# A change to a kernel

A Trainium2 kernel in raw Bass. Each change is traced through the code before it is run; then its result is given, and at the end why.

## The inputs

From the reference program:

~~~python
D_MODEL = 1024
BATCH = 1
SEQ = 256
DEPTH = 2
DEC_BATCH = 1
DEC_SEQ = 1024
PAST_LEN = 128
HEAD_DIM = 64
D_MIX = D_MODEL
ATT_WIDTH = D_MIX // 4
ATT_HEADS = ATT_WIDTH // HEAD_DIM
ATT_KV_HEADS = ATT_HEADS // 2
ATT_GROUP = ATT_HEADS // ATT_KV_HEADS
WINDOW = 128
BLOCK = 128
REL_BUCKETS = 32
REL_MAX_DIST = 128
SSD_WIDTH = D_MIX // 2
SSD_HEADS = SSD_WIDTH // HEAD_DIM
SSD_STATE = 64
SSD_GROUPS = 2
SSD_CONV = 5
SSD_CHUNK = 128
SSD_CONV_DIM = SSD_WIDTH + 2 * SSD_GROUPS * SSD_STATE
MLSTM_WIDTH = D_MIX // 4
MLSTM_HEADS = MLSTM_WIDTH // HEAD_DIM
MLSTM_CHUNK = 128
N_EXPERTS = 16
EC_CAPACITY = 2
EXPERT_FF = D_MODEL // 2
RMS_EPS = 1e-6
IN_SPLITS = (ATT_WIDTH, ATT_KV_HEADS * HEAD_DIM, ATT_KV_HEADS * HEAD_DIM,
             SSD_WIDTH, SSD_CONV_DIM, 2 * SSD_HEADS,
             MLSTM_WIDTH, MLSTM_WIDTH, MLSTM_WIDTH, MLSTM_WIDTH, 2 * MLSTM_HEADS, 2 * MLSTM_HEADS)
D_IN = sum(IN_SPLITS)
kernel_name = 'hybrid_bidir_attn_ssd_mlstm_ec_moe'
~~~

The reference program's inputs, by name, type and shape:

~~~text
x_prompt: float32 [1, 256, 1024]
x_sample: float32 [1, 1024, 1024]
mix_norm: float32 [2, 1024]
w_in: float32 [2, 1024, 2848]
attn_q_norm: float32 [2, 64]
attn_k_norm: float32 [2, 64]
attn_sink: float32 [2, 4]
rel_bias: float32 [32, 4]
ssd_conv_w: float32 [2, 5, 768]
ssd_conv_b: float32 [2, 768]
ssd_dt_bias: float32 [2, 2, 8]
ssd_a_log: float32 [2, 2, 8]
ssd_d: float32 [2, 8]
ssd_norm: float32 [2, 512]
mlstm_i_bias: float32 [2, 2, 4]
mlstm_f_bias: float32 [2, 2, 4]
mlstm_norm: float32 [2, 256]
w_out: float32 [2, 1024, 1024]
ffn_norm: float32 [2, 1024]
router: float32 [2, 1024, 16]
w_gate: float32 [2, 16, 1024, 512]
w_up: float32 [2, 16, 1024, 512]
w_down: float32 [2, 16, 512, 1024]
~~~

## The kernel

This version passes the check below. Parts that the changes do not touch are left out, as marked.

~~~python
import concourse.bass as bass
from concourse import mybir
from contextlib import ExitStack
import numpy as np
DEPTH, D = 2, 1024
SEQS = (256, 1024)
T = sum(SEQS)
P = 128
NC = T // P
NP = SEQS[0] // P
KD = D // P
HD = 64
SH, MH, AH = 8, 4, 4
# ... lines 14 to 19 left out
NEG = -1e30
# ... lines 21 to 30 left out
SLICES = [("xbc", 1024), ("xbc", 1280), ("xbc", 1536), ("z", 512), ("z", 768), ("qk", 1808), ("qk", 2064),
          ("v", 2320), ("o", 2576), ("att", 0), ("att", 256)]
GROUPS = [(0, 512), (512, 512), (1024, 256)]
UNITS = []
# ... lines 35 to 40 left out
U_XBC, U_Z, U_QK, U_VO, U_ATT = 0, 18, 38, 50, 70
# ... lines 42 to 56 left out
STEPS = [i for i in range(NC) if has_next(i)]
# ... lines 58 to 67 left out
def program(nc, wi, wo, wga, wup, wdn, par, cst, onehot, xp, xs_in, yp, ys, btab, h2p, h2s, flip):
# ... lines 69 to 72 left out
    with ctx:
# ... lines 74 to 76 left out
        MID = sb("MID", 2 * NC * 512 + 2 * 1284 + 2 * NC * 256 + 5120 + NC * 516)
        RING = sb("RING", 2 * KD * 256)
        SCR = sb("SCR", 4096)
        TMP = sb("TMP", 1536)
        cstt = sb("cstt", NCST)
        part = sb("part", NPAR)
        bias = sb("bias", AH * 384)
        small = sb("small", 1980)
        idxs = sb("idxs", E, U32)
        idxg = sb("idxg", NQ, U32)
        idxp = sb("idxp", E, U32)
# ... lines 88 to 93 stand in the diff
            o += n
            return MID[:, o - n:o]
# ... lines 96 to 104 left out
        qk_at = o
        QK = take(5120).rearrange("p (f t) -> p f t", f=4)
# ... lines 107 to 112 stand in the diff
        PREVM = MID[:, pv_at:pv_at + 2 * NC * 130].rearrange("p (d c h e) -> p d c h e", d=2, c=NC, h=2)
        QT = MID[:, bc_at:bc_at + 2 * T].rearrange("p (j t) -> p j t", j=2)
        WO = MID[:, pv_at:pv_at + KD * D].rearrange("p (k n) -> p k n", k=KD)
# ... lines 116 to 121 left out
        DM = SCR[:, :].rearrange("p (b d n) -> p b d n", b=2, d=2)
# ... lines 123 to 126 left out
        DMM = SCR[:, 0:2048].rearrange("p (b d h t) -> p b d h t", b=2, d=2, h=MH)
        KT = RING[:, 0:T]
        PSC = [SCR[:, 1536 * b:1536 * (b + 1)].rearrange("p (h k) -> p h k", h=AH) for b in range(2)]
        ident, tri = cstt[:, 0:P], [cstt[:, P:2 * P], cstt[:, 2 * P:3 * P]]
        ones1 = cstt[:, 3 * P:3 * P + 1]
        bia = bias[:, :].rearrange("p (h k) -> p h k", h=AH)
        EW = [MID[:, j * 12288:(j + 1) * 12288] for j in range(2)]
# ... lines 134 to 166 left out
        def tiny(n, parts=P):
            nonlocal small_at
            small_at += n
            return small[0:parts, small_at - n:small_at]
# ... lines 171 to 186 left out
        AL = per(tiny(NC * 24), 12)
        CS = per(tiny(NC * 24), 12)
        ECS = per(tiny(NC * 24), 12)
        WS = per(tiny(NC * 16), 8)
        DECG = per(tiny(NC * 8), 4)
        U = per(tiny(NC * 8), 4)
        MCOL = per(tiny(NC * 8), 4)
        SC = per(tiny(NC * 8), 4)
        EML = per(tiny(NC * 8), 4)
        WM = per(tiny(NC * 8), 4)
        SOLD = tiny(NC * 4).rearrange("p (d c n) -> p d c n", d=2, c=NC)
        NEGA = tiny(16)
        MPREV = tiny(2 * NC, 4).rearrange("p (d c) -> p d c", d=2)
# ... lines 200 to 206 stand in the diff
        assert small_at <= 1980, small_at
        def sem(name):
# ... lines 209 to 212 left out
        def layer_sem(name):
            layer_sems.append(sem(name))
            return layer_sems[-1]
# ... lines 216 to 239 left out
        xbc_made = layer_sem("xbc_made")
        xs_kept = layer_sem("xs_kept")
# ... lines 242 to 248 stand in the diff
        xsd_made = layer_sem("xsd_made")
        y_squared = layer_sem("y_squared")
# ... lines 251 to 260 stand in the diff
        a_squared = layer_sem("a_squared")
        a_rooted = layer_sem("a_rooted")
# ... lines 263 to 271 left out
        act_chain = layer_sem("act_chain")
# ... lines 273 to 293 left out
        md_exp = layer_sem("md_exp")
# ... lines 295 to 307 left out
        dve_chain = layer_sem("dve_chain")
# ... lines 309 to 314 left out
        urow_made = layer_sem("urow_made")
        rows_read = layer_sem("rows_read")
        rows_made = layer_sem("rows_made")
# ... lines 318 to 324 stand in the diff
        kt_turned = layer_sem("kt_turned")
# ... lines 326 to 332 stand in the diff
        a_turned = layer_sem("a_turned")
        a_normed = layer_sem("a_normed")
# ... lines 335 to 353 left out
        with nc.Block() as block:
            @block.sync
            def _(sp):
                sp.dma_start(cstt[:, :], cst[:, :]).then_inc(setup, 16)
                sp.dma_start(SCR[0:33, 0:NREL + AH], onehot[:, :]).then_inc(setup, 16)
                sp.dma_start(HT[:, 0:P], flip[:, :]).then_inc(setup, 16)
                sp.dma_start(yp[:, :], xp[:, :]).then_inc(x_copied[0], 16)
                sp.wait_ge(setup, 50)
                sp.dma_start(btab[:, 0:NREL], SCR[0:AH, 1024:1024 + NREL]).then_inc(setup, 16)
                sp.dma_start(ys[0:256, :], xs_in[0:256, :]).then_inc(x_copied[1], 16)
                sp.wait_ge(setup, 66)
                sp.dma_start(HT[:, P:P + AH * 384].rearrange("p (h k) -> p h k", h=AH),
                             bass.AP(tensor=btab.tensor, offset=0, ap=[[1, P], [512, AH], [1, 384]])).then_inc(setup, 16)
                for j in range(1, SEQS[1] // 256):
                    rows = slice(256 * j, 256 * (j + 1))
                    sp.dma_start(ys[rows, :], xs_in[rows, :]).then_inc(x_copied[1 + j], 16)
                sp.wait_ge(setup, 82)
# ... lines 371 to 387 left out
            def link(ins, to=own):
                n[to.num] = n.get(to.num, 0) + 1
                ins.then_inc(to, 1)
                eng.wait_ge(to, n[to.num])
# ... lines 392 to 394 left out
        with nc.Fori(0, DEPTH) as layer:
          with nc.Block() as block:
            @block.sync
            def _(sp):
                def load_parameters():
                    sp.dma_start(part[:, :], par[bass.ds(layer * P, P), :]).then_inc(par_loaded, 16)
# ... lines 401 to 408 left out
                def ring_load(i):
                    if i >= 2:
                        sp.wait_ge(slice_used, i - 1)
                    c0 = SLICES[i][1]
                    sp.dma_start(ring[i % 2], wi[bass.ds(layer * D, D), c0:c0 + 256]
                                 .rearrange("(k p) n -> p k n", p=P)).then_inc([ring_loaded0, ring_loaded1][i % 2], 16)
                def expert_load(e):
                    if e >= 2:
                        sp.wait_ge(gu_made, KF * (e - 1))
                    for dst, src in ((EG, wga), (EU, wup)):
                        sp.dma_start(dst[e % 2], src[bass.ds(layer * (E * D) + e * D, D), :]
                                     .rearrange("(k p) n -> p k n", p=P)).then_inc([ew_loaded0, ew_loaded1][e % 2], 16)
                    if e >= 2:
                        sp.wait_ge(down_part, 3 * (e - 1))
                    sp.dma_start(ED[e % 2], wdn[bass.ds(layer * (E * FF) + e * FF, FF), :]
                                 .rearrange("(k p) n -> p k n", p=P)).then_inc([ed_loaded0, ed_loaded1][e % 2], 16)
                for c in range(NC):
                    if c >= 4:
                        sp.wait_ge(ht_made, 2 * (c - 3))
                    if c % 2 == 0:
                        sp.wait_ge(x_copied[c // 2], 16)
                    sp.dma_start(XN[c % 4], x_rows(c)).then_inc(x_loaded[c % 4], 16)
                    if c == 1:
# ... lines 432 to 439 stand in the diff
                for c in range(2):
                    sp.dma_start(XO[c], x_rows(ORDER[c])).then_inc([xo_loaded0, xo_loaded1][c], 16)
                for c in range(NC):
                    sp.wait_ge(op_added, 2 * c + 2)
                    sp.dma_start(x_rows(ORDER[c]), XO[c % 2]).then_inc(x_stored[c % 2], 16)
                    sp.wait_ge(n2_scaled, c + 1)
                    sp.dma_start(h2_rows(ORDER[c]), H2[c % 2]).then_inc(h2_stored[c % 2], 16)
                    if c + 2 < NC:
                        sp.wait_ge(x_stored[c % 2], 16 * (c // 2 + 1))
                        sp.dma_start(XO[c % 2], x_rows(ORDER[c + 2])).then_inc([xo_loaded0, xo_loaded1][c % 2], 16)
                    if c == NC - 2:
                        sp.wait_ge(yt_made, 2 * NC)
                        expert_load(0)
                sp.wait_ge(op_made, 2 * NC)
# ... lines 454 to 456 left out
            def _(pool):
# ... lines 458 to 474 left out
                for n, i in enumerate(STEPS):
                    if n >= 2:
                        pool.wait_ge(state_made, n - 1)
                    for d in range(2):
                        c = scan_chunk(d, i)
                        link(pool.tensor_tensor(DXS[:, n % 2, d, :].rearrange("p (h e) -> p h e", h=SH),
# ... lines 481 to 487 stand in the diff
                                            pattern=[[0, SH], [sgn, P]], channel_multiplier=-sgn), d_masked)
                ssd_mask(0, 0)
                ssd_mask(0, 1)
                for c in range(NC + 1):
                    if c < NC:
                        if c >= 1:
                            pool.wait_ge(y_gated, c)
                        link(pool.tensor_tensor(TMP[:, 0:512].rearrange("p (h e) -> p h e", h=SH),
                                                XS[:, c, :].rearrange("p (h e) -> p h e", h=SH),
                                                pr("dskip").unsqueeze(2).to_broadcast([P, SH, HD]), ALU.mult), xsd_made)
                    if c >= 1:
                        pool.wait_ge(y_squared, c)
# ... lines 500 to 502 left out
                        ssd_mask(c + 1, 1)
# ... lines 504 to 513 stand in the diff
                    rroot(QKS[:, c, :], QKS[:, c, :], 6, 1.0 / HD, EPS, a_rooted)
                ml_mask(0, 0)
                ml_mask(0, 1)
                for c in range(NC + 1):
# ... lines 518 to 520 left out
                    if c >= 1:
                        pool.wait_ge(h_summed, c)
                        rroot(rsb, ssb, MH, 4.0 / HD, 4 * EPS, h_rooted)
                    if c >= 1:
                        attn_root(c - 1)
                for c in range(QK_FIRST, NC):
                    pool.wait_ge(a_turned, c - 1)
                    n = QKN[c % 2]
                    link(pool.tensor_tensor(n[:, 0:256].rearrange("p (j g e) -> p g j e", j=2, g=2),
                                            Z[:, c, 0:256].rearrange("p (g j e) -> p g j e", j=2, g=2),
                                            QKS[:, c, 0:4].rearrange("p (g j) -> p g j", g=2).unsqueeze(3).to_broadcast([P, 2, 2, HD]),
                                            ALU.mult))
                    link(pool.tensor_tensor(n[:, 256:384].rearrange("p (h e) -> p h e", h=2),
                                            Z[:, c, 256:384].rearrange("p (h e) -> p h e", h=2),
                                            QKS[:, c, 4:6].unsqueeze(2).to_broadcast([P, 2, HD]), ALU.mult), a_normed_late)
# ... lines 536 to 571 left out
            def _(act):
# ... lines 573 to 583 left out
                link(act.activation(NEGA, pr("alog"), ACT.Exp), softplus_exp)
                act.wait_ge(softplus_in, 1)
                link(act.activation(SPE, SPE, ACT.Exp, scale=-1.0), softplus_exp)
                def evac(u):
                    sl, kind, f, g = UNITS[u]
                    act.wait_ge(proj_made, u + 1)
                    src = ps[:, u % 2, :]
                    if kind == "xbc":
# ... lines 592 to 596 left out
                        if g == 0:
                            link(act.copy(RAW[f % 2][:, 2:258], src[:, 0:256]))
                            link(act.copy(RAW[f % 2][:, 260:516], src[:, 256:512]), proj_read)
                        else:
                            link(act.copy(RAW[f % 2][:, t0 + 4:t0 + 4 + n], src[:, 0:n]), proj_read)
                    elif kind == "z":
                        if u == U_Z:
                            act.wait_ge(wm_ready, 1)
                        link(act.copy(Z[:, g, f * 256:(f + 1) * 256], src[:, 0:256]), proj_read)
                    elif kind == "qk":
# ... lines 607 to 612 stand in the diff
                    else:
                        link(act.copy(Z[:, g, f * 256:(f + 1) * 256], src[:, 0:256]), proj_read)
                def conv_tanh(f):
# ... lines 616 to 619 left out
                    link(act.activation(XF[f % 2][:, 0:1282], ACC[f % 2][:, 0:1282], ACT.Tanh, scale=0.5), tanh_done)
# ... lines 621 to 633 left out
                link(act.activation(ECS, CS, ACT.Exp))
                link(act.activation(TMC, TMC, ACT.Exp))
# ... lines 636 to 647 left out
                link(act.activation(SC, DRC, ACT.Exp, scale=-1.0))
                link(act.activation(EML, BM, ACT.Exp, scale=-1.0), m_exps)
# ... lines 650 to 654 left out
                link(act.activation(WM, WMX, ACT.Exp), wm_ready)
# ... lines 656 to 664 left out
                for j, (c0, n) in enumerate(((0, 4), (4, 4), (8, 2))):
                    act.wait_ge(b_turned, j + 1)
                    link(act.copy(BT[:, c0:c0 + n, :], ps[:, 2 + j % 2, 0:n * P].rearrange("p (c n) -> p c n", c=n)), b_kept)
                for n in range(len(STEPS)):
# ... lines 669 to 675 stand in the diff
                evac(U_QK - 1)
                ssd_exp(0, 1)
                for c in range(NC + 1):
# ... lines 679 to 682 left out
                    if c < NC:
                        link(act.activation(TMP[:, 1024:1536], Z[:, c, :], ACT.Tanh, scale=0.5), z_tanh)
# ... lines 685 to 687 left out
                    if c < NC:
                        if c + 1 < NC:
                            ssd_exp(c + 1, 0)
                        evac(U_QK + 3 * c)
                        evac(U_QK + 3 * c + 1)
                        if c + 1 < NC:
                            ssd_exp(c + 1, 1)
                        evac(U_QK + 3 * c + 2)
                evac(U_ATT - 2)
# ... lines 697 to 707 stand in the diff
                    if c + 1 < NC:
                        ml_exp(c + 1, 0)
                    if c >= 2:
                        act.wait_ge(h_done, c - 1)
                    link(act.activation(OTH[c % 2], O[:, c, :], ACT.Tanh, scale=0.5), o_tanh)
# ... lines 713 to 715 left out
                def attn_exps(c):
# ... lines 717 to 720 left out
                    for h in range(AH):
                        v = PSC[c % 2][:, h, 0:nk * P]
                        link(act.activation(v, v, ACT.Exp, bias=ANMX[c % 2][:, h:h + 1], accum_out=ADEN[c % 2][:, h:h + 1]))
                    link(act.activation(AESK[c % 2], AESK[c % 2], ACT.Exp), sink_exp)
# ... lines 725 to 763 left out
            def _(dve):
                link = counter(dve, dve_chain)
                def tt(out, a, b, op, to=dve_chain):
                    link(dve.tensor_tensor(out, a, b, op), to)
# ... lines 768 to 774 left out
                def wide(a, n):
                    return a.unsqueeze(2).to_broadcast([a.shape[0], a.shape[1], n])
                def quarter(b):
                    return ps[:, b, :].rearrange("p (k t) -> p k t", k=4)
# ... lines 779 to 836 left out
                link(dve.tensor_copy(CS, ps[:, 5, 0:240].rearrange("p (c d n) -> p c d n", c=NC, d=2)))
                link(dve.tensor_copy(TOT, ps[:, 6, 0:240].rearrange("p (c d n) -> p c d n", c=NC, d=2)))
                tt(TMC, TOT[:, :, :, 0:8], CS[:, :, :, 0:8], ALU.subtract)
                for d in range(2):
                    tt(U[:, :, d, :], G[:, :, 16 + 4 * d:20 + 4 * d], CS[:, :, d, 8:12], ALU.subtract,
                       cs_read if d == 1 else dve_chain)
                conv(1)
                silu(0)
# ... lines 845 to 854 stand in the diff
                link(dve.tensor_copy(GROW, ps[0:4, 4, 256:276].rearrange("p (d c) -> p d c", d=2)), rows_read)
                for d in range(2):
                    for i in range(NC):
                        c = scan_chunk(d, i)
                        u, m = UROW[:, d, c * P:(c + 1) * P], MROW[:, d, c * P:(c + 1) * P]
                        if i in (0, NP):
                            link(dve.memset(MPREV[:, d, c:c + 1], NEG))
# ... lines 862 to 867 left out
                for d in range(2):
                    tt(UROW[:, d, :].rearrange("p (c t) -> p c t", c=NC), MROW[:, d, :].rearrange("p (c t) -> p c t", c=NC),
                       MPREV[:, d, :].unsqueeze(2).to_broadcast([4, NC, P]), ALU.subtract, rows_made)
# ... lines 871 to 873 left out
                link(dve.tensor_copy(MCOL, ps[:, 5, 0:80].rearrange("p (c d n) -> p c d n", c=NC, d=2)), mcol_kept)
                link(dve.tensor_copy(DRC, ps[:, 5, 80:160].rearrange("p (c d n) -> p c d n", c=NC, d=2)))
                tt(BM, MCOL, CS[:, :, :, 8:12], ALU.add, mcol_read)
# ... lines 877 to 879 left out
                tt(WMX, U, ps[:, 6, 0:80].rearrange("p (c d n) -> p c d n", c=NC, d=2), ALU.subtract, wm_diff)
# ... lines 881 to 890 left out
                for n, i in enumerate(STEPS):
                    dve.wait_ge(state_made, n + 1)
                    for d in range(2):
                        c, cn = scan_chunk(d, i), scan_chunk(d, i + 1)
                        tt(TMP[:, 0:256].rearrange("p (h e) -> p h e", h=4), PREV[:, d, c, :].rearrange("p (h e) -> p h e", h=4),
                           wide(DECG[:, c, d, :], HD), ALU.mult)
                        tt(PREV[:, d, cn, :], ps[:, 4, 256 * d:256 * d + 256], TMP[:, 0:256], ALU.add,
                           state_kept if d == 1 else dve_chain)
# ... lines 899 to 910 stand in the diff
                        dve.wait_ge(d_exp, 2 * c + d + 1)
                        cb = ps[:, 4, 0:256].rearrange("p (g t) -> p g t", g=2)
                        for g in range(2):
                            v = DM[:, c % 2, d, g * 512:(g + 1) * 512].rearrange("p (h t) -> p h t", h=4)
                            tt(v, v, cb[:, g, :].unsqueeze(1).to_broadcast([P, 4, P]), ALU.mult, w_made)
                def ssd_output(c):
                    dve.wait_ge(y_made, c + 1)
# ... lines 918 to 921 left out
                    for d in range(2):
                        tt(t.rearrange("p (g h e) -> p g h e", g=2, h=4),
                           ps[:, 6:8, 256 * d:256 * d + 256].rearrange("p g (h e) -> p g h e", h=4),
                           ECS[:, c, d, 0:8].rearrange("p (g h) -> p g h", g=2).unsqueeze(3).to_broadcast([P, 2, 4, HD]), ALU.mult, y_read if d == 1 else dve_chain)
# ... lines 926 to 941 left out
                def weigh_keys(n):
# ... lines 943 to 945 left out
                    for d in range(2):
                        c = scan_chunk(d, STEPS[n])
                        tt(heads(WK[n % 2][:, 256 * d:256 * d + 256], 4), heads(ps[:, 4 + 2 * (n % 2), 256 * d:256 * d + 256], 4),
                           wide(WM[:, c, d, :], HD), ALU.mult, wk_made)
                weigh_keys(0)
                for n, i in enumerate(STEPS):
                    if n + 1 < len(STEPS):
                        weigh_keys(n + 1)
                    dve.wait_ge(mstate_made, n + 1)
                    for d in range(2):
                        c, cn = scan_chunk(d, i), scan_chunk(d, i + 1)
                        tmp = TMP[:, 1024:1154].rearrange("p (h e) -> p h e", h=2)
# ... lines 958 to 968 stand in the diff
                        dve.wait_ge(md_exp, 2 * c + d + 1)
                        tt(DMM[:, c % 2, d], DMM[:, c % 2, d], quarter(2), ALU.mult, mw_made)
# ... lines 971 to 973 left out
                def ml_read(c):
                    dve.wait_ge(nd_made, c + 1)
                    for d in range(2):
                        tt(t4.rearrange("p (j q) e -> p q j e", q=2),
                           ps[:, 4:8:3, 130 * d:130 * d + 130].rearrange("p q (j e) -> p q j e", j=2),
                           SC[:, c, d, :].rearrange("p (j q) -> p q j", q=2).unsqueeze(3).to_broadcast([P, 2, 2, 65]), ALU.mult)
                        tt(nd[d], heads(ps[:, 5 + d, 0:260], 4), t4, ALU.add, nd_read)
                def ml_output(c):
# ... lines 982 to 987 left out
                    for d in range(2):
                        tt(hd if d else hs, nd[d][:, :, 0:HD], wide(rec[:, 4 * d:4 * d + 4], HD), ALU.mult)
# ... lines 990 to 1001 left out
                def attn_norm(c):
# ... lines 1003 to 1006 left out
                    tt(n[:, 0:256].rearrange("p (j g e) -> p g j e", j=2, g=2),
                       Z[:, c, 0:256].rearrange("p (g j e) -> p g j e", j=2, g=2),
                       QKS[:, c, 0:4].rearrange("p (g j) -> p g j", g=2).unsqueeze(3).to_broadcast([P, 2, 2, HD]), ALU.mult)
                    tt(heads(n[:, 256:384], 2), heads(Z[:, c, 256:384], 2), wide(QKS[:, c, 4:6], HD), ALU.mult, a_normed)
# ... lines 1011 to 1016 left out
                def attn_shift(c):
# ... lines 1018 to 1024 left out
                    tt(v, ps[:, 2:6, 0:nk * P], bia[:, :, b0:b0 + nk * P], ALU.add, s_read)
                    link(dve.tensor_reduce(out=m, in_=v, axis=AX, op=ALU.max))
# ... lines 1027 to 1046 stand in the diff
                        attn_norm(c - 4)
                    if c + 1 < NC:
# ... lines 1049 to 1061 left out
                def attn_output(c):
# ... lines 1063 to 1067 left out
                    tt(heads(Z[:, c, 0:256], 4), heads(ps[:, c % 2, 0:256], 4), wide(r, HD), ALU.mult, a_done)
# ... lines 1069 to 1193 left out
            def _(pe):
                fence = counter(pe, pe_fence)
                def mm(out, a, b, start=True, stop=True):
                    return pe.matmul(out, a, b, start=start, stop=stop)
# ... lines 1198 to 1227 left out
                def unit(u):
                    sl, kind, f, g = UNITS[u]
                    pe.wait_ge([ring_loaded0, ring_loaded1][sl % 2], 16 * (sl // 2 + 1))
                    if u >= 2:
                        pe.wait_ge(proj_read, u - 1)
                    for k in range(KD):
                        if kind in ("xbc", "qk"):
                            t0, n = GROUPS[g]
                            last = mm(ps[:, u % 2, 0:n], ring[sl % 2][:, k, (f % 2) * P:(f % 2 + 1) * P], hT[:, k, t0:t0 + n],
                                      k == 0, k == KD - 1)
                        else:
                            last = mm(ps[:, u % 2, 0:256], hT[:, k, g * P:(g + 1) * P], ring[sl % 2][:, k, :], k == 0, k == KD - 1)
                    last.then_inc(proj_made, 1)
                    if u in LAST_UNIT:
                        pe.wait_ge(proj_made, u + 1)
                        pe.sem_inc(slice_used, 1)
                def turn_xs(f):
                    pe.wait_ge(xbc_made, f + 1)
                    for j, (c0, n) in enumerate(((0, 4), (4, 4), (8, 2))):
                        if f or j == 2:
                            pe.wait_ge(xs_kept, 3 * f + (1 if j == 2 else 0))
                        for c in range(c0, c0 + n):
                            last = pe.transpose(ps[:, 2 + j % 2, (c - c0) * P:(c - c0 + 1) * P],
                                                XF[f % 2][:, tcol(c):tcol(c) + P], ident)
                        last.then_inc(xs_turned, 1)
                pe.wait_ge(gate_rows_kept, NC)
                for u in range(0, 6):
                    unit(u)
                pe.wait_ge(al_made, 2)
                csp = ps[:, 5, 0:240].rearrange("p (c d n) -> p c d n", c=NC, d=2)
                for d in range(2):
                    mm(csp[:, :, d, :], tri[d], AL[:, :, d, :])
                last = mm(ps[:, 6, 0:240], ones1.to_broadcast([P, P]), AL)
                last.then_inc(cs_made, 1)
                for u in range(6, 9):
                    unit(u)
                pe.wait_ge(cs_read, 1)
# ... lines 1265 to 1270 stand in the diff
                last.then_inc(urow_made, 1)
                unit(9)
                pe.wait_ge(rows_read, 1)
                turn_xs(0)
                for u in range(10, 12):
                    unit(u)
                pe.wait_ge(rows_made, 2)
                for d in range(2):
                    for c in range(NC):
                        for row, at in ((MROW, 0), (UROW, 80)):
                            last = mm(ps[:, 5, at + c * 8 + d * 4:at + c * 8 + d * 4 + 4], row[:, d, c * P:(c + 1) * P], ident[0:4, 0:4])
                last.then_inc(mcol_made, 1)
                turn_xs(1)
                for u in range(12, 15):
                    unit(u)
# ... lines 1286 to 1289 left out
                for d in range(2):
                    at = ident[:, last_of(d):last_of(d) + 1]
                    mm(mlp[:, :, d, :], at.to_broadcast([P, P]), MCOL[:, :, d, :])
                    for q in range(2):
                        last = mm(sop[64 * q:64 * q + 64, d], at.to_broadcast([P, HD]),
# ... lines 1295 to 1297 left out
                for u in range(15, 18):
                    unit(u)
                turn_xs(3)
                for u in range(U_Z, U_Z + Z_AHEAD):
                    unit(u)
                pe.wait_ge(xbc_made, 5)
                pe.wait_ge(xs_kept, 12)
                for j, (c0, n) in enumerate(((0, 4), (4, 4), (8, 2))):
                    if j == 2:
                        pe.wait_ge(b_kept, 1)
                    for c in range(c0, c0 + n):
                        last = pe.transpose(ps[:, 2 + j % 2, (c - c0) * P:(c - c0 + 1) * P], BC[:, 0, tcol(c):tcol(c) + P], ident)
                    last.then_inc(b_turned, 1)
                pe.wait_ge(b_kept, 3)
                for n, i in enumerate(STEPS):
                    for u in z_units(n):
                        unit(u)
                    pe.wait_ge(dxs_made, 2 * n + 2)
                    if n >= 1:
                        pe.wait_ge(state_kept, n)
                    for d in range(2):
                        for g in range(2):
# ... lines 1320 to 1332 stand in the diff
                        pe.wait_ge(w_made, 4 * c)
                    fence(mm(ps[:, 4, 0:P], BC[0:64, 0, t:t + P], BC[0:64, 1, t:t + P]))
                    mm(ps[:, 4, P:2 * P], BC[64:P, 0, t:t + P], BC[64:P, 1, t:t + P]).then_inc(cb_made, 1)
                def ssd_sum(c):
# ... lines 1337 to 1340 left out
                    for h in range(SH):
                        for d in range(2):
                            mm(ps[:, 5, h * HD:(h + 1) * HD], DM[:, c % 2, d, h * P:(h + 1) * P], XS[:, c, h * HD:(h + 1) * HD],
                               d == 0, d == 1)
                    for d in range(2):
                        for g in range(2):
# ... lines 1347 to 1366 stand in the diff
                unit(U_ATT - 2)
                unit(U_ATT - 1)
# ... lines 1369 to 1371 left out
                def turn_keys(n):
                    if n >= 2:
                        pe.wait_ge(wk_made, 2 * (n - 1))
                    for d in range(2):
                        c = scan_chunk(d, STEPS[n])
                        for q in range(2):
                            last = pe.transpose(ps[:, 4 + 2 * (n % 2), 256 * d + q * P:256 * d + (q + 1) * P],
                                                QK[:, 2 + q, c * P:(c + 1) * P], ident)
                    last.then_inc(kt_turned, 1)
                turn_keys(0)
                unit(U_ATT)
                for n, i in enumerate(STEPS):
                    if n + 1 < len(STEPS):
                        turn_keys(n + 1)
                    unit(U_ATT + 1 + n)
# ... lines 1387 to 1389 left out
                    for d in range(2):
                        c = scan_chunk(d, i)
                        for h in range(MH):
                            q = h % 2
                            last = mm(ps[64 * q:64 * q + 64, 5 + 2 * (n % 2), 256 * d + 65 * (h // 2):256 * d + 65 * (h // 2) + 65],
                                      WK[n % 2][:, 256 * d + HD * h:256 * d + HD * (h + 1)], V[:, c, h, :])
                    last.then_inc(mstate_made, 1)
# ... lines 1397 to 1411 stand in the diff
                    for h in (0, 2, 1, 3):
                        if h == 1:
                            fence(last)
                        b = 64 * (h % 2)
                        last = mm(ps[:, 2, h * P:(h + 1) * P], QK[b:b + 64, 2 + h // 2, c * P:(c + 1) * P],
                                  QK[b:b + 64, h // 2, c * P:(c + 1) * P])
                    last.then_inc(st_made, 1)
                def ml_sum(c):
# ... lines 1420 to 1422 left out
                    for d in range(2):
                        for h in range(MH):
                            mm(ps[:, 5 + d, 65 * h:65 * h + 65], DMM[:, c % 2, d, h, :], V[:, c, h, :])
                    for h in (0, 2, 1, 3):
                        b = 64 * (h % 2)
                        for d in range(2):
# ... lines 1429 to 1443 stand in the diff
                    if c < QK_FIRST:
                        pe.wait_ge(a_normed, c + 1)
# ... lines 1446 to 1451 left out
                    for j in range(3):
                        last = pe.transpose(ps[:, (c + 1) % 2, j * P:(j + 1) * P], QKN[c % 2][:, j * P:(j + 1) * P], ident)
                    last.then_inc(a_turned, 1)
                def scores(c):
# ... lines 1456 to 1459 left out
                    for h in range(AH):
                        g, j = h // 2, h % 2
                        last = mm(ps[:, 2 + h, 0:nk * P], QT[64 * g:64 * g + 64, j, c * P:(c + 1) * P],
# ... lines 1463 to 1661 left out
    arrays.update(flip=np.ascontiguousarray(np.eye(P, dtype=np.float32)[::-1]), par=parameters(x), cst=cst, onehot=np.concatenate([hot, table], axis=1),
                  x_prompt=np.ascontiguousarray(x["x_prompt"][0]), x_sample=np.ascontiguousarray(x["x_sample"][0]))
# ... lines 1664 to 1675 left out
~~~

## The check

Each version is built for the chip and then run in the instruction-level simulator with its race detector on. The run must end, and the outputs must be finite and agree with the reference within bounds. A version can fail by a data race, a semaphore race, a deadlock, NaN or inf, wrong values, a read of memory that it has not written, or a refusal by the build. The simulator fills memory that was never written with NaN and refuses most reads of bytes that still belong to an earlier tile.

## Change 1, to the kernel above

~~~diff
--- before.py
+++ after.py
@@ -88,6 +88,8 @@
         idxus = sb("idxus", CAPS, U32, 2 * E)
         idxup = sb("idxup", CAPP, U32, E)
         ps = ctx.enter_context(nc.psum_tensor("ps", [P, 8, 512], F32))
+        csr = nc.dram_tensor("cs_rows", (24 * NC, P), F32, kind="Internal").ap()
+        mrr = nc.dram_tensor("m_rows", (8 * NC, P), F32, kind="Internal").ap()
         o = 0
         def take(n):
             nonlocal o
@@ -107,6 +109,7 @@
         VO = take(NC * 516)
         V = VO[:, 0:NC * 260].rearrange("p (c h e) -> p c h e", c=NC, h=MH)
         O = VO[:, NC * 260:NC * 516].rearrange("p (c n) -> p c n", c=NC)
+        CSROW = MID[0:12 * NC, qk_at + 2568:qk_at + 2568 + 2 * P].rearrange("p (j t) -> p j t", j=2)
         XF = [MID[:, qk_at + 1284 * j:qk_at + 1284 * (j + 1)] for j in range(2)]
         UROW = VO[0:4, 0:2 * T].rearrange("p (d t) -> p d t", d=2)
         MROW = VO[0:4, 2 * T:4 * T].rearrange("p (d t) -> p d t", d=2)
@@ -200,7 +203,6 @@
         GROW = tiny(2 * NC, 4).rearrange("p (d c) -> p d c", d=2)
         ss, rs = tiny(NC), tiny(NC)
         ssb, rsb, halfn, den, rec, mx = (tiny(8) for _ in range(6))
-        MR = tiny(P, 8 * NC)
         AMX, AESK, ANMX, ADEN = ([tiny(AH) for _ in range(2)] for _ in range(4))
         gts, gtp = tiny(E), tiny(E)
         dslice = tiny(1)
@@ -242,7 +244,12 @@
         ws_made = layer_sem("ws_made")
         state_made = layer_sem("state_made")
         dxs_made = layer_sem("dxs_made")
-        csb_read = layer_sem("csb_read")
+        csrow_made = layer_sem("csrow_made")
+        csrow_stored = layer_sem("csrow_stored")
+        mrow_stored = layer_sem("mrow_stored")
+        cs_loaded = [layer_sem(f"cs_loaded{j}") for j in range(2)]
+        m_loaded = [layer_sem(f"m_loaded{j}") for j in range(2)]
+        d_shifted = layer_sem("d_shifted")
         d_masked = layer_sem("d_masked")
         y_gated = layer_sem("y_gated")
         y_read = layer_sem("y_read")
@@ -251,10 +258,7 @@
         y_rooted = layer_sem("y_rooted")
         mcol_made = layer_sem("mcol_made")
         v_ones = layer_sem("v_ones")
-        mb_read = layer_sem("mb_read")
         st_made = layer_sem("st_made")
-        mrow_made = layer_sem("mrow_made")
-        mrow_kept = layer_sem("mrow_kept")
         md_masked = layer_sem("md_masked")
         h_summed = layer_sem("h_summed")
         h_rooted = layer_sem("h_rooted")
@@ -318,7 +322,6 @@
         mcol_kept = layer_sem("mcol_kept")
         mlast_made = layer_sem("mlast_made")
         state_kept = layer_sem("state_kept")
-        csb_made = layer_sem("csb_made")
         y_made = layer_sem("y_made")
         cb_made = layer_sem("cb_made")
         w_made = layer_sem("w_made")
@@ -326,7 +329,6 @@
         mstate_made = layer_sem("mstate_made")
         wk_made = layer_sem("wk_made")
         mstate_kept = layer_sem("mstate_kept")
-        mb_made = layer_sem("mb_made")
         nd_made = layer_sem("nd_made")
         mw_made = layer_sem("mw_made")
         nd_read = layer_sem("nd_read")
@@ -432,8 +434,36 @@
                         load_parameters()
                     if c in (3, 5):
                         ring_load(c // 2 - 1)
-                for i in range(2, len(SLICES)):
+                ring_load(2)
+                sp.wait_ge(csrow_made, 1)
+                sp.dma_start(csr.rearrange("(j r) t -> r j t", j=2), CSROW).then_inc(csrow_stored, 16)
+                sp.wait_ge(rows_made, 2)
+                for d in range(2):
+                    sp.dma_start(mrr.rearrange("(c d h) t -> d h c t", c=NC, d=2)[d],
+                                 MROW[:, d, :].rearrange("p (c t) -> p c t", c=NC)).then_inc(mrow_stored, 16)
+                for i in range(3, 7):
                     ring_load(i)
+                def cs_load(c):
+                    if c >= 2:
+                        sp.wait_ge(y_made, c - 1)
+                    sp.dma_start(DM[:, c % 2],
+                                 bass.AP(tensor=csr.tensor, offset=c * 24 * P, ap=[[0, P], [12 * P, 2], [1, 8 * P]])).then_inc(cs_loaded[c % 2], 16)
+                def m_load(c):
+                    if c >= 2:
+                        sp.wait_ge(nd_made, c - 1)
+                    sp.dma_start(DMM[:, c % 2].rearrange("p d h t -> p (d h t)"),
+                                 bass.AP(tensor=mrr.tensor, offset=c * 8 * P, ap=[[0, P], [1, 8 * P]])).then_inc(m_loaded[c % 2], 16)
+                sp.wait_ge(csrow_stored, 16)
+                sp.wait_ge(state_made, len(STEPS))
+                for c in range(NC):
+                    cs_load(c)
+                    if c in (2, 4, 8):
+                        ring_load({2: 7, 4: 8, 8: 9}[c])
+                ring_load(10)
+                sp.wait_ge(mrow_stored, 32)
+                sp.wait_ge(y_made, NC)
+                for c in range(NC):
+                    m_load(c)
                 sp.wait_ge(nd_made, NC)
                 sp.dma_start(WO, wo[bass.ds(layer * D, D), :].rearrange("(k p) n -> p k n", p=P)).then_inc(wo_loaded, 16)
                 sp.wait_ge(slice_used, len(SLICES))
@@ -481,7 +511,8 @@
                                                 XS[:, c, :].rearrange("p (h e) -> p h e", h=SH),
                                                 WS[:, c, d, :].unsqueeze(2).to_broadcast([P, SH, HD]), ALU.mult), dxs_made)
                 def ssd_mask(c, d):
-                    pool.wait_ge(csb_read, 2 * c + d + 1)
+                    if d == 0:
+                        pool.wait_ge(cs_loaded[c % 2], 16 * (c // 2 + 1))
                     v = DM[:, c % 2, d, :].rearrange("p (h t) -> p h t", h=SH)
                     sgn = 1 if d == 0 else -1
                     link(pool.affine_select(out=v, in_=v, compare_op=ALU.is_ge, fill=NEG, base=0,
@@ -504,10 +535,11 @@
                 pool.wait_ge(mcol_made, 1)
                 link(pool.memset(V[:, :, :, HD:HD + 1], 1.0), v_ones)
                 def ml_mask(c, d):
-                    pool.wait_ge(mb_read, 2 * c + d + 1)
+                    if d == 0:
+                        pool.wait_ge(m_loaded[c % 2], 16 * (c // 2 + 1))
                     v = DMM[:, c % 2, d]
                     sgn = 1 if d == 0 else -1
-                    link(pool.affine_select(out=v, in_=v, compare_op=ALU.is_ge, fill=NEG, base=0,
+                    link(pool.affine_select(out=v, in_=v, compare_op=ALU.is_ge, fill=-NEG, base=0,
                                             pattern=[[0, MH], [sgn, P]], channel_multiplier=-sgn), md_masked)
                 def attn_root(c):
                     pool.wait_ge(a_squared, c + 1)
@@ -607,6 +639,8 @@
                         t0, n = GROUPS[g]
                         link(act.mul(QK[:, f, t0:t0 + n], src[:, 0:n], 1.0 if f < 2 else HD ** -0.5), proj_read)
                     elif kind == "v":
+                        if u == U_VO:
+                            act.wait_ge(mrow_stored, 32)
                         link(act.copy(V[:, g, :, 0:HD], src[:, 0:256].rearrange("p (h e) -> p h e", h=MH)), proj_read)
                     elif kind == "o":
                         link(act.copy(O[:, g, :], src[:, 0:256]), proj_read)
@@ -669,7 +703,7 @@
                     for u in z_units(n):
                         evac(u)
                 def ssd_exp(c, d):
-                    act.wait_ge(d_masked, 2 * c + d + 1)
+                    act.wait_ge(d_shifted, 2 * c + d + 1)
                     link(act.activation(DM[:, c % 2, d, :], DM[:, c % 2, d, :], ACT.Exp), d_exp)
                 evac(U_QK - 2)
                 ssd_exp(0, 0)
@@ -697,11 +731,11 @@
                 evac(U_ATT - 1)
                 for i in range(NC):
                     evac(U_ATT + i)
-                act.wait_ge(mrow_made, 1)
-                link(act.copy(MR, ps[0:8 * NC, 3, 0:P]), mrow_kept)
                 def ml_exp(c, d):
                     act.wait_ge(md_masked, 2 * c + d + 1)
-                    link(act.activation(DMM[:, c % 2, d], DMM[:, c % 2, d], ACT.Exp), md_exp)
+                    for h in range(MH):
+                        v = DMM[:, c % 2, d, h, :]
+                        link(act.activation(v, v, ACT.Exp, bias=U[:, c, d, h:h + 1], scale=-1.0), md_exp if h == MH - 1 else act_chain)
                 ml_exp(0, 0)
                 ml_exp(0, 1)
                 for c in range(NC):
@@ -845,10 +879,11 @@
                 dve.wait_ge(state_exps, 2)
                 for d in range(2):
                     tt(WS[:, :, d, :], TMC[:, :, d, :], SPV[:, :, 8 * d:8 * d + 8], ALU.mult, ws_made if d == 1 else dve_chain)
+                dve.wait_ge(urow_made, 1)
+                link(dve.tensor_copy(CSROW, ps[0:12 * NC, 7, 256:512].rearrange("p (j t) -> p j t", j=2)), csrow_made)
                 dve.wait_ge(ln_done, 1)
                 for d in range(2):
                     tt(CS[:, :, d, 0:8], CS[:, :, d, 0:8], LND[:, :, 8 * d:8 * d + 8], ALU.subtract)
-                dve.wait_ge(urow_made, 1)
                 for d in range(2):
                     for j, (t0, n) in enumerate(GROUPS):
                         link(dve.tensor_copy(UROW[:, d, t0:t0 + n], ps[0:4, 2 + 3 * d + j, 0:n]))
@@ -899,12 +934,9 @@
                 def heads(a, h=SH):
                     return a.rearrange("p (h e) -> p h e", h=h)
                 def ssd_exponents(c, d):
-                    dve.wait_ge(csb_made, 2 * c + d + 1)
-                    if c >= 2:
-                        dve.wait_ge(y_made, c - 1)
-                    tt(DM[:, c % 2, d, :].rearrange("p (h t) -> p h t", h=SH),
-                       ps[:, 2:4, :].rearrange("p b (h t) -> p (b h) t", h=4),
-                       wide(CS[:, c, d, 0:8], P), ALU.subtract, csb_read)
+                    dve.wait_ge(d_masked, 2 * c + d + 1)
+                    v = DM[:, c % 2, d, :].rearrange("p (h t) -> p h t", h=SH)
+                    tt(v, v, wide(CS[:, c, d, 0:8], P), ALU.subtract, d_shifted)
                 def ssd_weights(c):
                     dve.wait_ge(cb_made, c + 1)
                     for d in range(2):
@@ -958,11 +990,6 @@
                         tt(tmp, PREVM[:, d, c], wide(SOLD[:, d, c, :], 65), ALU.mult)
                         tt(PREVM[:, d, cn], ps[:, 5 + 2 * (n % 2), 256 * d:256 * d + 130].rearrange("p (h e) -> p h e", h=2),
                            tmp, ALU.add, mstate_kept)
-                def ml_exponents(c, d):
-                    dve.wait_ge(mb_made, 2 * c + d + 1)
-                    if c >= 2:
-                        dve.wait_ge(nd_made, c - 1)
-                    tt(DMM[:, c % 2, d], wide(U[:, c, d, :], P), quarter(3), ALU.subtract, mb_read)
                 def ml_weights(c):
                     dve.wait_ge(st_made, c + 1)
                     for d in range(2):
@@ -1027,20 +1054,14 @@
                     tt(m, m, pr("sink"), ALU.max)
                     tt(e, pr("sink"), m, ALU.subtract)
                     ts(n, m, -1.0, None, ALU.mult, to=s_shift)
-                ml_exponents(0, 0)
-                ml_exponents(0, 1)
                 ml_weights(0)
                 for c in range(NC):
                     if c >= 1:
                         ml_read(c - 1)
-                    if c + 1 < NC:
-                        ml_exponents(c + 1, 0)
                     if c >= 2:
                         ml_gate(c - 2)
                     if c >= 1:
                         ml_output(c - 1)
-                    if c + 1 < NC:
-                        ml_exponents(c + 1, 1)
                     if c >= 1:
                         attn_square(c - 1)
                     if c in (4, 5):
@@ -1265,6 +1286,9 @@
                 for d in range(2):
                     for c in range(NC):
                         pe.transpose(ps[0:4, 2 + 3 * d + c // 4, (c % 4) * P:(c % 4 + 1) * P], U[:, c, d, :], ident)
+                for j in range(2):
+                    pe.transpose(ps[0:12 * NC, 7, 256 + P * j:256 + P * (j + 1)],
+                                 CS[:, 5 * j:5 * j + 5].rearrange("p c d n -> p (c d n)"), ident)
                 for d in range(2):
                     for c in range(NC):
                         last = mm(ps[0:4, 4, 256 + d * NC + c:257 + d * NC + c], AL[:, c, d, 8:12], ones1)
@@ -1320,13 +1344,6 @@
                             last = mm(ps[64 * g:64 * g + 64, 4, 256 * d:256 * d + 256], BT[:, scan_chunk(d, i), 64 * g:64 * g + 64],
                                       DXS[:, n % 2, d, 256 * g:256 * g + 256])
                     last.then_inc(state_made, 1)
-                def ssd_cumulative(c, d):
-                    if 2 * c + d >= 1:
-                        pe.wait_ge(csb_read, 2 * c + d)
-                    for h in range(SH):
-                        last = mm(ps[:, 2 + h // 4, (h % 4) * P:(h % 4 + 1) * P],
-                                  AL[:, c, d, h:h + 1].to_broadcast([P, P]), tri[d])
-                    last.then_inc(csb_made, 1)
                 def ssd_products(c):
                     t = tcol(c)
                     if c >= 1:
@@ -1347,20 +1364,13 @@
                             last = mm(ps[:, 6 + g, 256 * d:256 * d + 256], BC[64 * g:64 * g + 64, 1, t:t + P],
                                       PREV[64 * g:64 * g + 64, d, c, :])
                     last.then_inc(y_made, 1)
-                ssd_cumulative(0, 0)
                 unit(U_QK - 2)
-                ssd_cumulative(0, 1)
                 unit(U_QK - 1)
                 pe.wait_ge(state_kept, len(STEPS))
                 ssd_products(0)
                 for c in range(NC):
-                    if c + 1 < NC:
-                        ssd_cumulative(c + 1, 0)
-                    unit(U_QK + 3 * c)
-                    unit(U_QK + 3 * c + 1)
-                    if c + 1 < NC:
-                        ssd_cumulative(c + 1, 1)
-                    unit(U_QK + 3 * c + 2)
+                    for u in range(U_QK + 3 * c, U_QK + 3 * c + 3):
+                        unit(u)
                     if c + 1 < NC:
                         ssd_products(c + 1)
                     ssd_sum(c)
@@ -1397,15 +1407,6 @@
                 for u in range(U_ATT + 1 + len(STEPS), U_ATT + NC):
                     unit(u)
                 pe.wait_ge(mstate_kept, 2 * len(STEPS))
-                pe.transpose(ps[0:8 * NC, 3, 0:P], MCOL.rearrange("p c d n -> p (c d n)"), ident).then_inc(mrow_made, 1)
-                pe.wait_ge(mrow_kept, 1)
-                def ml_rows(c, d):
-                    if 2 * c + d >= 1:
-                        pe.wait_ge(mb_read, 2 * c + d)
-                    for h in range(MH):
-                        r = 8 * c + 4 * d + h
-                        last = mm(ps[:, 3, h * P:(h + 1) * P], ident[0:8 * NC, r:r + 1].to_broadcast([8 * NC, P]), MR)
-                    last.then_inc(mb_made, 1)
                 def ml_products(c):
                     if c >= 1:
                         pe.wait_ge(mw_made, 2 * c)
@@ -1429,15 +1430,10 @@
                             last = mm(ps[:, 4 + 3 * (h % 2), 130 * d + 65 * (h // 2):130 * d + 65 * (h // 2) + 65],
                                       QK[b:b + 64, h // 2, c * P:(c + 1) * P], PREVM[b:b + 64, d, c, h // 2, :])
                     last.then_inc(nd_made, 1)
-                ml_rows(0, 0)
                 ml_products(0)
-                ml_rows(0, 1)
-                for c in range(NC):
-                    if c + 1 < NC:
-                        ml_rows(c + 1, 0)
+                for c in range(NC):
                     unit(U_ATT + NC + c)
                     if c + 1 < NC:
-                        ml_rows(c + 1, 1)
                         ml_products(c + 1)
                     ml_sum(c)
                 def turn_qk(c):
~~~

### Trace

1. Hunks in order.
 - DRAM tensors `csr` (240×128) and `mrr` (80×128) are added.
 - `CSROW` is added at `qk_at+2568`, 120 partitions by 256 columns, inside QK's 5120. `MR` is removed.
 - Semaphores: eight are added (`csrow_made`, `csrow_stored`, `mrow_stored`, two `cs_loaded`, two `m_loaded`, `d_shifted`) and six removed.
 - SP stores CS rows and M rows, then loads them broadcast into `DM` and `DMM`, with ring loads 3 to 10 rescheduled.
 - Pool masks wait for the loads; the mLSTM fill becomes `-NEG`.
 - ACT: V evacuation waits `mrow_stored`; `ssd_exp` waits `d_shifted`; `ml_exp` becomes four activations with bias U and scale -1.
 - DVE copies `CSROW` from bank 7, moves the `urow_made` wait earlier, subtracts in place after the mask, and loses `ml_exponents`.
 - PE gains two transposes into bank 7 and loses `ssd_cumulative`, `ml_rows` and the MCOL transpose.

2. Does the CS row layout agree end to end? `CS[:, 5*j:5*j+5]` flattened gives 120 columns, row c'·24+d·12+n. The store places row r of half j at `csr` row 120j+r, so chunk c begins at row 24c. The load's offset `c*24*P`, step `12*P` over d, and run of 8·P take n = 0..7. For c=9 the last row is 216+12+7=235, below 240. The destination `DM[:, c % 2]` is [128,2,1024] and matches.

3. Bank 7 in PSUM: U transposes for d=1 use `2 + 3*d + c // 4`, so c=8,9 land in bank 7 columns 0 to 255. The new ones take 256 to 511, each 128 wide, on 120 partitions. These transposes overwrite and accumulate nothing, so clearing the bank's bits harms nobody. `urow_made` sits on a later matmul; matmuls complete in program order by the Trainium skill's TensorE page, so the DVE copy sees both.

4. Is CS raw when PE transposes it? DVE's copy into CS is linked and complete before `cs_read`, and PE waits `cs_read` 1. The destructive `CS - LND` subtraction now follows `dve.wait_ge(urow_made, 1)`, so the overwrite comes after the transposes. PE needs nothing from `ln_done` before `urow_made` in the printed code: units 6 to 8 and `cs_read` suffice. The order is sound.

5. Who else owns CSROW's bytes? XF covers `qk_at` to +2567, so CSROW begins just past it. QK with f=2 covers +2560 to +3839 and overwrites it, first at unit 44. ACT reaches `evac(44)` only after `ssd_exp(0,0)`, which waits `d_shifted`, then `d_masked`, then `cs_loaded`, then SP's `csrow_stored` 16. The placement of RAW and ACC is in omitted lines and stays open.

6. MROW is VO columns 2560 to 5119, while V runs to 2599. Can Pool's ones memset hit column 2599 while the DMA still reads it? Its own wait is only `mcol_made`, which the DMA does not raise. The memset follows Pool's SSD loop, though, which ends on `y_squared` 10. Chunk 9 is gated with `z_tanh` of chunk 9, issued by ACT in iteration 9. ACT passed `evac(50)` in iteration 4, where `act.wait_ge(mrow_stored, 32)` stands. The chain orders the memset; O's evacuations at units 60 to 69 come after `evac(50)` as well.

7. `mrr` row is 8c+4d+h; the store `[d]` view is [h,c,t], matching `MROW[:, d, :]` split by c. `rows_made` 2 follows the last MROW write on DVE. The load of 8·P at `c*8*P` gives d,h,t, as `DMM` flattens.

8. Semaphore sharing between DMAs: `mrow_stored` is awaited only at its full 32. `cs_loaded[c%2]`: load c+2 waits `y_made` c+1, meaning chunk c was loaded and consumed. Likewise `m_loaded` through `nd_made`. No wait can be met by a neighbour's partial count.

9. WAR on `DM`: cs_load(0) waits `state_made` 8, so earlier readers in the state matmuls are finished. For c=2, `y_made` 1 covers ssd_sum(0); for c=9, `y_made` 8 covers chunk 7. `DMM` b0 and b1 both lie in DM's b=0 half; m_load(0) waits `y_made` 10, past all DM readers. Whether WK uses SCR columns 0 to 2047 is in lines 123 to 126, left out.

10. SP deadlock? ring_load(6) waits `slice_used` 5, so unit 37. PE runs 36 and 37 right after the states; unit 37 needs `proj_read` 36, evac(35), which precedes ACT's `ssd_exp(0, 0)`. cs_load(0) then issues. Next, ring_load(7) after cs_load(2) needs unit 43: PE iteration 1, `proj_read` 42, evac(41), after ssd_exp(2,0), which needs only cs_load(2), already issued. ring_load(8) needs unit 49: evac(47) after ssd_exp(4,0), fed by cs_load(4), again earlier in the queue. ring_load(9) needs unit 59 in iteration 7, before y_made 8 is demanded. ring_load(10) needs unit 69, run after the loop. Unit 50 finds slice 7 and unit 60 slice 8 loaded. Ring order does not close a cycle.

11. Does the DVE–Pool reversal close one? `ssd_exponents(c+1)` now waits Pool's mask of chunk c+1, which Pool issues in iteration c after `y_gated` c and `y_squared` c, that is after chunk c-1 is gated. If DVE's call to `ssd_exponents(c+1,0)` stands before `ssd_output(c-1)`, DVE blocks for ever; if after, every wait is met. That order was harmless before, because DVE then fed Pool. The calls are in lines 926 to 941, left out. The natural form, exponents of c+1 after output of c-1 and before output of c, is safe. The question remains the largest open one.

12. Values. SSD: masked to -1e30, then minus CS, then exp gives 0; unmasked is cs_t minus the adjusted CS, as before. mLSTM: exp(-m+U), with masked +1e30 becoming exp(-1e30)=0. Bias `U[:, c, d, h:h+1]` is a [128,1] SBUF operand, legal on ScalarE. The four activations raise `md_exp` only once per d, matching `2 * c + d + 1`; each earlier one is linked on `act_chain`.

13. Removed waits: `csb_read` and `mb_read` guarded banks 2 and 3, which the SSD rows and M rows no longer write; the products' bank 4 is guarded by `state_kept` 8, and `b_kept` 3 covers the earlier bank 2 and 3 readers. `y_made` and `nd_made` guards moved to SP. Pool's `d == 1` masks follow their d=0 wait in the same queue.

14. Weighing: no printed line shows a fault. The riskiest access is the memset at column 2599 against the MROW store, closed by `act.wait_ge(mrow_stored, 32)` through ACT's program order. A hang from the hidden DVE call order ranks first among the residual risks, then hidden overlaps of SCR and CSROW. The forecast is a pass.

Verdict before the run: it passes the check (chance of passing: 70 in 100).

### Result

The version failed with a data race.

~~~text
RaceCondition: Single-core race (core 0)
WRITE(TMP) without proper synchronization with prior op READ(TMP) which is DVE instruction #196, but this WRITE is only synchronized with DVE instructions through #192.
Prior Instruction I-3375 : DVE TensorTensor wait:S[dve_chain]>=131 out=[dt.float32@MID_set+15880:[[28208, 128], [1, 256]]] in=[dt.float32@ps_set+2304:[[4096, 128], [1, 256]], dt.float32@TMP_set:[[1536, 128], [1, 256]]] op=AluOpType.add  update:S[state_kept]++1
Current Instruction I-723 :  PL TensorTensor wait:S[d_masked]>=2 out=[dt.float32@TMP_set:[[1536, 128], [1, 512]]] in=[dt.float32@MID_set+5120:[[28208, 128], [1, 512]], dt.float32@part_set+114:[[250, 128], [1, 8], [0, 64]]] op=AluOpType.mult  update:S[xsd_made]++1
~~~

## Trying a fix

Pool I-723 writes `TMP[:, 0:512]` for chunk 0; DVE I-3375, the last state add (bank 4, column 256, so d=1), reads `TMP[:, 0:256]` as instruction #196. `state_made` 8 needs only `state_kept` 7, DVE through #192; its four last operations follow. Pool formerly waited `csb_read`, raised after the whole DVE loop. The change replaced it by `cs_loaded`, whose load follows `sp.wait_ge(state_made, len(STEPS))`. A repair can supply `state_kept` 8. Put in SP's wait, it implies `state_made` 8 and passes through `cs_loaded` to Pool. A like order went with `mb_read`: `m_load(0)` waits `y_made`, not DVE's last mLSTM state update on `TMP[:, 1024:1154]`. ACT's `OTH` and `WK` likely share such scratch, so `m_load` should await `mstate_kept` 16.

~~~diff
--- before.py
+++ after.py
@@ -455,5 +455,5 @@
                                  bass.AP(tensor=mrr.tensor, offset=c * 8 * P, ap=[[0, P], [1, 8 * P]])).then_inc(m_loaded[c % 2], 16)
                 sp.wait_ge(csrow_stored, 16)
-                sp.wait_ge(state_made, len(STEPS))
+                sp.wait_ge(state_kept, len(STEPS))
                 for c in range(NC):
                     cs_load(c)
@@ -463,4 +463,5 @@
                 sp.wait_ge(mrow_stored, 32)
                 sp.wait_ge(y_made, NC)
+                sp.wait_ge(mstate_kept, 2 * len(STEPS))
                 for c in range(NC):
                     m_load(c)
~~~

`state_kept` 8 covers DVE #196 before the first broadcast load, hence before Pool's write. DVE's state loop needs no such load. `mstate_kept` reaches 16 without any `m_load`: `ring_load(10)` is already issued, and Pool's `v_ones` memset precedes its first `ml_mask`. Neither wait should close a cycle. What remains is the left-out DVE order around `ssd_exponents`, which could hide a deadlock, and unprinted scratch placements. A pass is likelier than not. Chance of passing: 79 in 100.

The patched version passed the check.

The run confirms that the order now suffices and that neither new wait closes a cycle; the patched version was not run on a chip. The `state_kept` wait cures the fault, holding back the `DM` loads as well as Pool's product. The `mstate_kept` wait rests on a guess at left-out places for `OTH` and `WK`. No run tested it alone or showed a need for it, and it gives up overlap of the `DMM` loads with the mLSTM state loop.

## Why change 1 failed

The deciding rule is in the Trainium skill's overview: engines synchronise only through semaphores, and unsynchronised access to the same memory is a hazard. Before the change, the wait on `csb_read` in `ssd_mask(0, 0)` kept Pool behind DVE's position after the state loop, because `ssd_exponents` is defined, and so called, after that loop.

A chip could thus get a wrong `PREV`. The 1 MiB load and two masks likely give DVE time to finish; that timing was not run.

The trace in hindsight. Step 13 failed. It said the removed `csb_read` and `mb_read` "guarded banks 2 and 3" and took that for their whole work, though Pool's own mask had waited on `csb_read`.

Step 9 came close: it took `state_made` 8 as the end of "the state matmuls" but examined only `DM` and `DMM`, which lie in `SCR`. `TMP` was never visited, though the printed DVE loop waits `state_made, n + 1` and only then touches `TMP[:, 0:256]`, while Pool's c=0 product has no wait of its own (`if c >= 1`). Setting those beside SP's wait shows the gap.

Step 14 consequently named the wrong riskiest access, and its "no printed line shows a fault" is false: the lines that race are printed. Step 11's open question about the DVE–Pool order did not bite: the patched version leaves that order alone, and its run ended. Steps 6 and 10 recount correctly.

To carry over. When a wait is removed or replaced, here by a wait on a DMA, list everything the old wait ordered, scratch buffers included. Check what the new wait proves, through the DMA's own trigger where there is one: a matmul's completion does not show that the engine evacuating its result is done.
